# A change to a kernel

A Trainium2 kernel in Tile for eight cores. Each change is traced through the code before it is run; then its result is given, and at the end why.

## The reference

~~~python
import math
import jax, jax.numpy as jnp
from jax import lax
import numpy as np
D_MODEL = 1024
BATCH = 1
SEQ = 512
DEPTH = 1
CHUNK = 64
MIX_A_WIDTH = D_MODEL // 2
MIX_B_WIDTH = D_MODEL - MIX_A_WIDTH
A_GROUPS = 8
A_GROUP_DIM = MIX_A_WIDTH // A_GROUPS
A_BLOCK = 128
B_HEADS = 8
B_HEAD_DIM = MIX_B_WIDTH // B_HEADS
B_LEFT_CHUNKS = 8
B_BAND = (B_LEFT_CHUNKS + 1) * CHUNK
REL_CLIP = 128
PEER_HEADS = 8
PEER_NKEYS = 128
PEER_EXPERTS = PEER_NKEYS * PEER_NKEYS
PEER_QDIM = 256
PEER_HALF = PEER_QDIM // 2
PEER_TOPK = 16
PEER_TOKEN_BLOCK = 128
IN_COLS = 2 * MIX_A_WIDTH + 3 * MIX_B_WIDTH
EPS = 1e-6
NEG_INF = -1e30
kernel_name = "hybrid_gmlp_chunkattn_peer_block"
def rms_norm(x, g):
    xf = x.astype(jnp.float32)
    y = xf * lax.rsqrt(jnp.mean(xf * xf, axis=-1, keepdims=True) + EPS)
    return (y * g.astype(jnp.float32)).astype(x.dtype)
def gmlp_spatial_gating(u, v, norm_g, w_s, b_s):
    bsz, s, _ = u.shape
    u = jax.nn.gelu(u)
    v = rms_norm(jax.nn.gelu(v), norm_g)
    nblk = s // A_BLOCK
    v = v.reshape(bsz, nblk, A_BLOCK, A_GROUPS, A_GROUP_DIM)
    pos = jnp.arange(A_BLOCK)
    mask = (pos[None, :] // CHUNK) <= (pos[:, None] // CHUNK)
    w = jnp.where(mask[None], w_s, jnp.zeros_like(w_s)).astype(v.dtype)
    sp = jnp.einsum('gij,bnjgc->bnigc', w, v) + b_s.T.astype(v.dtype)[None, None, :, :, None]
    return u * sp.reshape(bsz, s, MIX_A_WIDTH)
def banded_chunk_attention(q, k, v, q_g, k_g, rel_bias):
    bsz, s, _ = q.shape
    nc = s // CHUNK
    pad = B_LEFT_CHUNKS * CHUNK
    q = rms_norm(q.reshape(bsz, nc, CHUNK, B_HEADS, B_HEAD_DIM), q_g)
    k = rms_norm(k.reshape(bsz, s, B_HEADS, B_HEAD_DIM), k_g)
    v = v.reshape(bsz, s, B_HEADS, B_HEAD_DIM)
    padw = ((0, 0), (pad, 0), (0, 0), (0, 0))
    kp = jnp.pad(k, padw).reshape(bsz, nc + B_LEFT_CHUNKS, CHUNK, B_HEADS, B_HEAD_DIM)
    vp = jnp.pad(v, padw).reshape(bsz, nc + B_LEFT_CHUNKS, CHUNK, B_HEADS, B_HEAD_DIM)
    band_idx = jnp.arange(nc)[:, None] + jnp.arange(B_LEFT_CHUNKS + 1)[None, :]
    kb = kp[:, band_idx].reshape(bsz, nc, B_BAND, B_HEADS, B_HEAD_DIM)
    vb = vp[:, band_idx].reshape(bsz, nc, B_BAND, B_HEADS, B_HEAD_DIM)
    scores = jnp.einsum('bcihd,bcjhd->bhcij', q, kb).astype(jnp.float32) * (B_HEAD_DIM ** -0.5)
    qi = jnp.arange(CHUNK)[:, None] + pad
    kj = jnp.arange(B_BAND)[None, :]
    rel_idx = jnp.clip(qi - kj, -REL_CLIP, REL_CLIP) + REL_CLIP
    bias = rel_bias.astype(jnp.float32)[:, rel_idx]
    valid = kj >= (pad - jnp.arange(nc)[:, None] * CHUNK)
    scores = scores + bias[None, :, None]
    scores = jnp.where(valid[None, None, :, None, :], scores, NEG_INF)
    p = jax.nn.softmax(scores, axis=-1).astype(v.dtype)
    out = jnp.einsum('bhcij,bcjhd->bcihd', p, vb)
    return out.reshape(bsz, s, MIX_B_WIDTH)
def peer_ffn(x, w_query, sub_keys, expert_u, expert_v):
    bsz, s, d = x.shape
    tokens = x.reshape(-1, PEER_TOKEN_BLOCK, d)
    def block(xb):
        q = (xb @ w_query).reshape(PEER_TOKEN_BLOCK, PEER_HEADS, 2, PEER_HALF)
        sc = jnp.einsum('thpd,hpkd->thpk', q, sub_keys).astype(jnp.float32)
        s_top, i_top = lax.top_k(sc, PEER_TOPK)
        cand = s_top[:, :, 0, :, None] + s_top[:, :, 1, None, :]
        cand_idx = i_top[:, :, 0, :, None] * PEER_NKEYS + i_top[:, :, 1, None, :]
        cand = cand.reshape(PEER_TOKEN_BLOCK, PEER_HEADS, PEER_TOPK * PEER_TOPK)
        cand_idx = cand_idx.reshape(PEER_TOKEN_BLOCK, PEER_HEADS, PEER_TOPK * PEER_TOPK)
        best, pos = lax.top_k(cand, PEER_TOPK)
        eidx = jnp.take_along_axis(cand_idx, pos, axis=-1)
        g = jax.nn.softmax(best, axis=-1)
        u = jnp.take(expert_u, eidx, axis=0)
        h = jax.nn.gelu(jnp.einsum('thkd,td->thk', u, xb))
        vv = jnp.take(expert_v, eidx, axis=0)
        return jnp.einsum('thk,thkd->td', (g * h.astype(jnp.float32)).astype(xb.dtype), vv)
    return lax.map(block, tokens).reshape(bsz, s, d)
def setup_float32(seed: int = 0) -> dict:
    key = jax.random.key(0)
    ks = jax.random.split(key, 16)
    f32 = jnp.float32
    nrm = lambda k, shape, sc: jax.random.normal(k, shape, f32) * sc
    return {
        "x": nrm(ks[0], (BATCH, SEQ, D_MODEL), 1.0),
        "ln_mix_g": 1.0 + nrm(ks[1], (DEPTH, D_MODEL), 0.02),
        "w_in": nrm(ks[2], (DEPTH, D_MODEL, IN_COLS), D_MODEL ** -0.5),
        "gmlp_norm_g": 1.0 + nrm(ks[3], (DEPTH, MIX_A_WIDTH), 0.02),
        "gmlp_w_s": nrm(ks[4], (DEPTH, A_GROUPS, A_BLOCK, A_BLOCK), A_BLOCK ** -0.5),
        "gmlp_b_s": 1.0 + nrm(ks[5], (DEPTH, A_GROUPS, A_BLOCK), 0.1),
        "q_norm_g": 1.0 + nrm(ks[6], (DEPTH, B_HEAD_DIM), 0.02),
        "k_norm_g": 1.0 + nrm(ks[7], (DEPTH, B_HEAD_DIM), 0.02),
        "rel_bias": nrm(ks[8], (DEPTH, B_HEADS, 2 * REL_CLIP + 1), 0.1),
        "w_out": nrm(ks[9], (DEPTH, D_MODEL, D_MODEL), D_MODEL ** -0.5),
        "ln_ffn_g": 1.0 + nrm(ks[10], (DEPTH, D_MODEL), 0.02),
        "peer_w_query": nrm(ks[11], (DEPTH, D_MODEL, PEER_HEADS * PEER_QDIM), D_MODEL ** -0.5),
        "peer_sub_keys": nrm(ks[12], (DEPTH, PEER_HEADS, 2, PEER_NKEYS, PEER_HALF), PEER_HALF ** -0.5),
        "peer_u": nrm(ks[13], (DEPTH, PEER_EXPERTS, D_MODEL), D_MODEL ** -0.5),
        "peer_v": nrm(ks[14], (DEPTH, PEER_EXPERTS, D_MODEL), 0.1),
    }
def reference_float32(x, ln_mix_g, w_in, gmlp_norm_g, gmlp_w_s, gmlp_b_s, q_norm_g, k_norm_g, rel_bias,
              w_out, ln_ffn_g, peer_w_query, peer_sub_keys, peer_u, peer_v):
    a0, a1 = MIX_A_WIDTH, 2 * MIX_A_WIDTH
    q0, k0, v0 = a1, a1 + MIX_B_WIDTH, a1 + 2 * MIX_B_WIDTH
    for l in range(DEPTH):
        xn = rms_norm(x, ln_mix_g[l])
        proj = xn @ w_in[l]
        a_out = gmlp_spatial_gating(proj[..., :a0], proj[..., a0:a1],
                                    gmlp_norm_g[l], gmlp_w_s[l], gmlp_b_s[l])
        b_out = banded_chunk_attention(proj[..., q0:k0], proj[..., k0:v0], proj[..., v0:],
                                       q_norm_g[l], k_norm_g[l], rel_bias[l])
        x = x + jnp.concatenate([a_out, b_out], axis=-1) @ w_out[l]
        x = x + peer_ffn(rms_norm(x, ln_ffn_g[l]), peer_w_query[l], peer_sub_keys[l],
                         peer_u[l], peer_v[l])
    return x
_drawn_inputs = setup_float32
def setup_float32(seed=0):
    import zlib
    import numpy as np
    out = dict(_drawn_inputs(seed))
    spreads = {}
    factors = {'ln_mix_g': 3.742,
     'gmlp_norm_g': 23.152,
     'q_norm_g': 8.0,
     'k_norm_g': 8.0,
     'rel_bias': 23.138,
     'ln_ffn_g': 64.0,
     'gmlp_b_s': 3.573}
    for name, (base, spread) in spreads.items():
        noise = np.random.default_rng([zlib.crc32(name.encode()), seed]).standard_normal(out[name].shape)
        drawn = base * np.exp(spread * noise) if base else spread * noise
        out[name] = __import__('jax').numpy.asarray(drawn.astype(out[name].dtype))
    for name, factor in factors.items():
        out[name] = (out[name] * factor).astype(out[name].dtype)
    return out
def setup_inputs():
    return {k: jnp.asarray(v).astype(jnp.bfloat16) for k, v in setup_float32(0).items()}
def reference(**inputs):
    out = reference_float32(**{k: v.astype(jnp.float32) for k, v in inputs.items()})
    return jax.tree.map(lambda v: v.astype(jnp.bfloat16), out)
~~~

## The kernel

This version passes the check below. Parts that the changes do not touch are left out, as marked.

~~~python
import collections
import contextlib
import concourse.bass as bass
from concourse import mybir
F32 = mybir.dt.float32
BF = mybir.dt.bfloat16
FR = mybir.dt.float32r
FH = mybir.dt.float16
U32 = mybir.dt.uint32
I32 = mybir.dt.int32
AF = mybir.ActivationFunctionType
ALU = mybir.AluOpType
AX = mybir.AxisListType
ET = mybir.EngineType
GROUPS = [list(range(8))]
EPS = 1e-6
NT = 3
NEG = -1e30
STARTS = [0, 16, 24, 29, 33, 36, 38, 40] + list(range(42, 50))
COUNTS = [16, 8, 5, 4, 3, 2, 2, 2]
def input_shard_spec():
    c = ("core_a", "core_b", "hbm")
    return {
        "gmlp_norm_g": (None, c),
        "gmlp_w_s": (None, c, None, None),
        "gmlp_b_s": (None, c, None),
        "rel_bias": (None, c, None),
        "peer_w_query": (None, None, c),
        "peer_sub_keys": (None, c, None, None, None),
        "peer_u": (None, c, None),
        "peer_v": (None, c, None),
    }
def kernel(tc, ins, outs):
    with tc.manual_schedule(engines={ET.PE, ET.Activation, ET.DVE, ET.SP}):
        _body(tc, ins, outs)
def _body(tc, ins, outs):
    nc = tc.nc
    V, S, P, T, Y = nc.vector, nc.scalar, nc.gpsimd, nc.tensor, nc.sync
    ordered = []
    def exchange(out, in_, stream, behind=(), **kw):
        block = nc.cur_bb.bb.instructions
        n = len(block)
        with tc.collective(replica_groups=GROUPS, shared_outs=[out], sems=1, stream=stream) as cc:
            (sem,) = cc.sems
            inc = cc.remote_dma_broadcast_einops(out, in_, remote_sem=sem, **kw)
            cc.wait_inc(sem, inc, acquire=[out])
        for first in behind:
            after(first, next(i for i in block[n:] if i.engine == ET.Pool), "ahead of the exchange on its engine")
        mine = [i for i in block[n:] if i.engine == ET.Pool]
        if ordered:
            dep = mybir.DependencyInfo(mybir.DependencyClass.NoSync, mybir.DependencyReason.SCHED_ONLY)
            tc.add_manual_dep(mine[0], ordered[-1].name, dep, reason="exchanges go out in this order")
            ordered[:] = mine[-1:]
        return block[-1]
    def inst(i):
        return i if isinstance(i, mybir.Instruction) else i.ins
    def after(first, then, reason):
        tc.add_manual_dep(inst(then), inst(first).name, mybir.DependencyInfo(mybir.DependencyClass.Sync, mybir.DependencyReason.DATA), reason=reason)
    with contextlib.ExitStack() as st:
        sb = st.enter_context(tc.tile_pool(name="sb", bufs=1))
        tk = st.enter_context(tc.tile_pool(name="tk", bufs=1))
        ps = st.enter_context(tc.tile_pool(name="ps", bufs=1, space=bass.MemoryType.PSUM))
        dr = st.enter_context(tc.tile_pool(name="dr", bufs=1, space=bass.MemoryType.DRAM))
        def psA(shape, dt, name):
            return ps.tile(shape, dt, name=name, tag="A", bufs=2)
        def psB(shape, dt, name):
            return ps.tile(shape, dt, name=name, tag="B", bufs=2)
        def psC(shape, dt, name):
            return ps.tile(shape, dt, name=name, tag="C", bufs=2)
        def psU(shape, dt, name):
            return ps.tile(shape, dt, name=name, tag="U", bufs=2)
        early = contextlib.ExitStack()
        er = early.enter_context(tc.tile_pool(name="early", bufs=1))
        first = contextlib.ExitStack()
        fr = first.enter_context(tc.tile_pool(name="first", bufs=1, side="right"))
        fill = collections.deque()
        def F(engines):
            for e in engines:
                if fill:
                    fill.popleft()(e)
        pid = S.partition_id()
        idb = sb.tile([128, 128], BF, name="idb")
        P.memset(idb[:], 1.0)
        P.affine_select(out=idb[:], in_=idb[:], pattern=[[-1, 128]], compare_op=ALU.is_equal, fill=0.0, base=0, channel_multiplier=1)
        flip = er.tile([128, 128], BF, name="flip")
        P.memset(flip[:], 1.0)
        P.affine_select(out=flip[:], in_=flip[:], pattern=[[1, 128]], compare_op=ALU.is_equal, fill=0.0, base=-127, channel_multiplier=1)
        vecs = sb.tile([32, 128], BF, name="vecs")
        V.memset(vecs[:], 0.0)
        x = [er.tile([128, 1024], BF, name="xin", tag="big", bufs=8) for _ in range(4)]
        def load_x(a):
            Y.dma_start(out=x[a][:], in_=ins["x"][0][128 * a:128 * a + 128, :])
        win = fr.tile([128, 8, 5, 64], BF, name="win")
        def load_w(eng, index, j):
            eng.dma_start(
                out=win[:, :, j, :],
                in_=ins["w_in"][0][:, bass.ds(index * 64 + 512 * j, 64)].rearrange("(k p) c -> p k c", p=128),
            )
        for j in (2, 3, 4):
            load_w(S, pid, j)
        rb = er.tile([1, 257], BF, name="rb")
# ... lines 102 to 104 left out
        dum = sb.tile([1, 8], F32, name="dum")
        V.memset(dum[:], 0.0)
        S.activation(out=dum[:, 0:1], in_=dum[:, 1:2], func=AF.Gelu_apprx_tanh)
# ... lines 108 to 110 left out
        ones = sb.tile([32, 128], F32, name="ones")
        V.memset(ones[:], 1.0)
        eps = sb.tile([128, 2], F32, name="eps")
        V.memset(eps[:, 0:1], EPS)
        V.memset(eps[:, 1:2], 1.0)
        onesb = sb.tile([128, 128], BF, name="onesb")
        V.memset(onesb[:], 1.0)
        pw = sb.tile([128, 8], F32, name="pw")
        V.memset(pw[:], -0.5)
        idz = sb.tile([32, 64], BF, name="idz")
        V.memset(idz[:], 0.0)
        V.tensor_copy(idz[:, 0:32], idb[0:32, 0:32])
        cst = sb.tile([128, 2, 16], BF, name="cst")
        for j in range(16):
            V.memset(cst[:, 0, j:j + 1], float(STARTS[j]))
            V.memset(cst[:, 1, j:j + 1], float(STARTS[j] - (STARTS[j - 1] if j else 0)))
        sel = sb.tile([128, 3, 16], BF, name="sel")
        V.memset(sel[:], 0.0)
        with nc.allow_low_precision(reason="sum of one-hots"):
            V.tensor_reduce(out=sel[:, 1, :], in_=idb[:].rearrange("p (r t) -> p t r", t=16), axis=AX.X, op=ALU.add)
        erow = er.tile([1, 640], BF, name="erow")
        V.memset(erow[:, 639:640], 0.0)
# ... lines 133 to 135 left out
        escr = dr.tile([1, 640], BF, name="escr")
# ... lines 137 to 139 left out
        wsr = er.tile([128, 128], BF, name="wsr")
        Y.dma_start(out=wsr[:], in_=ins["gmlp_w_s"][0, 0])
        sk = er.tile([128, 2, 128], BF, name="sk")
        gvb = er.tile([128, 64], BF, name="gvb")
        Y.dma_start(out=gvb[:], in_=ins["gmlp_norm_g"][0].partition_broadcast(128))
        UT = sb.tile([128, 16, 8, 128], BF, name="UT")
        for i in range(NT):
            Y.dma_start_transpose(out=UT[:, i], in_=ins["peer_u"][0][128 * i:128 * i + 128, :])
            if i == 0:
                biasr = er.tile([128, 512], BF, name="biasr")
# ... lines 150 to 156 left out
        idf = sb.tile([128, 128], F32, name="idf")
        P.tensor_copy(idf[:], idb[:])
        idr = sb.tile([128, 128], FR, name="idr")
        P.tensor_copy(idr[:], idf[:])
        warm = psA([128, 8, 128], BF, "warm")
        def dummy(n):
            for i in range(n):
                T.transpose(warm[:, i % 8, :], idb[:], idb[:])
        dummy(18)
        def warmup(n):
            w = psU([128, 8, 128], BF, "u_p")
            for i in range(n):
                T.transpose(w[:, i % 8, :], idb[:], idb[:])
        gcol = sb.tile([128, 32], F32, name="gcol")
        def rsqrt_mean(out, ss, n):
            V.tensor_scalar(out=out, in0=ss, scalar1=1.0 / n, scalar2=EPS, op0=ALU.mult, op1=ALU.add)
            return P.tensor_tensor(out=out, in0=out, in1=pw[0:out.shape[0], 0:out.free_size()], op=ALU.pow)
        def rsqrt_act(out, ss, n):
            S.activation(out=out, in_=ss, func=AF.Ln, scale=1.0 / n, bias=eps[0:out.shape[0], 0:1])
            return S.activation(out=out, in_=out, func=AF.Exp, scale=-0.5)
        def warm_a(n):
            w = psA([128, 8, 128], BF, "u_a")
            for i in range(n):
                T.transpose(w[:, i % 8, :], idb[:], idb[:])
        wp = fr.tile([128, 8, 5, 64], FR, name="wp")
        for j in (2, 3, 4):
            P.tensor_copy(wp[:, :, j, :], win[:, :, j, :])
        def cast_w(j):
            S.activation(out=wp[:, :, j, :], in_=win[:, :, j, :], func=AF.Copy)
        ssx = er.tile([128, 4], F32, name="ssx")
        rx = er.tile([128, 4], F32, name="rx")
        junk = er.tile([128, 1024], BF, name="junk")
        uvg = er.tile([128, 4, 2, 64], F32, name="uvg")
        qkv = er.tile([128, 4, 3, 64], F32, name="qkv")
        va = er.tile([128, 4, 64], BF, name="va")
        ssv = [er.tile([128, 2], F32, name=f"ssv{h}") for h in range(2)]
        ssvr = [er.tile([128, 8, 2], F32, name=f"ssvr{h}") for h in range(2)]
        xT = [fr.tile([128, 8, 256], FR, name=f"xT{h}") for h in range(2)]
        xts = {}
        def transpose_x(a):
            xts[a] = psB([128, 8, 128], BF, "xt_p")
            for k in range(8):
                T.transpose(xts[a][:, k, :], x[a][:, 128 * k:128 * k + 128], idb[:])
        def evac_x(a, k0=0, k1=8):
            h, j = a // 2, a % 2
            V.tensor_tensor(out=xT[h][:, k0:k1, 128 * j:128 * j + 128], in0=xts[a][:, k0:k1, :], in1=gcol[:, k0:k1].unsqueeze(2).to_broadcast([128, k1 - k0, 128]), op=ALU.mult)
        def evac_x_act(a):
            h, j = a // 2, a % 2
            for k in range(8):
                S.activation(out=xT[h][:, k, 128 * j:128 * j + 128], in_=xts[a][:, k, :], func=AF.Copy, scale=gcol[:, k:k + 1])
        def square_x(a):
            return S.activation(out=junk[:], in_=x[a][:], func=AF.Square, accum_out=ssx[:, a:a + 1])
        pps = {}
        def project_part(a, pool, name, j0, j1):
            h, j = a // 2, a % 2
            pp = pool([128, 512], F32, name)
            for k in range(8):
                T.matmul(pp[:, 0:64 * (j1 - j0)], lhsT=xT[h][:, k, 128 * j:128 * j + 128], rhs=wp[:, k, j0:j1, :].rearrange("p j c -> p (j c)"), start=(k == 0), stop=(k == 7))
            return pp
        def project_qkv(a):
            pps[a, 1] = project_part(a, psU, "qkv_p", 2, 5)[:, 0:192]
        def project_uv(a):
            pps[a, 0] = project_part(a, psA, "uv_p", 0, 2)[:, 0:128]
        def project(a):
            pp = project_part(a, psA, "proj_p", 0, 5)
            pps[a, 0], pps[a, 1] = pp[:, 0:128], pp[:, 128:320]
        def proj_act(a):
            h, j = a // 2, a % 2
            S.activation(out=uvg[:, a, :, :].rearrange("p j c -> p (j c)"), in_=pps[a, 0], func=AF.Gelu_apprx_tanh, scale=rx[:, a:a + 1])
            S.activation(out=junk[:, 0:64], in_=uvg[:, a, 1, :], func=AF.Square, accum_out=ssv[h][:, j:j + 1])
        def gelu_half1():
            w = junk[:].bitcast(F32)[:, 0:256]
            u = uvg[:, 2:4, :, :].rearrange("p a j c -> p (a j c)")
            V.tensor_tensor(out=w, in0=u, in1=u, op=ALU.mult)
            V.tensor_scalar(out=w, in0=w, scalar1=0.044715, scalar2=1.0, op0=ALU.mult, op1=ALU.add)
            V.tensor_tensor(out=w, in0=w, in1=u, op=ALU.mult)
            S.activation(out=w, in_=w, func=AF.Exp, scale=-2 * 0.7978845608028654)
            S.activation(out=w, in_=w, func=AF.Ln, bias=eps[:, 1:2])
            S.activation(out=w, in_=w, func=AF.Exp, scale=-1.0)
        def gelu_half1_end():
            w = junk[:].bitcast(F32)[:, 0:256]
            u = uvg[:, 2:4, :, :].rearrange("p a j c -> p (a j c)")
            V.tensor_tensor(out=u, in0=w, in1=u, op=ALU.mult)
        def gelu_half1_sums():
            for j in range(2):
                S.activation(out=junk[:, 512:576], in_=uvg[:, 2 + j, 1, :], func=AF.Square, accum_out=ssv[1][:, j:j + 1])
        def proj_x(a):
            V.tensor_scalar(out=uvg[:, a, :, :].rearrange("p j c -> p (j c)"), in0=pps[a, 0], scalar1=rx[:, a:a + 1], scalar2=-7.5, op0=ALU.mult, op1=ALU.max)
        def proj_dve(a):
            V.tensor_scalar(out=qkv[:, a, :, :].rearrange("p j c -> p (j c)"), in0=pps[a, 1], scalar1=rx[:, a:a + 1], scalar2=None, op0=ALU.mult)
        gqk = er.tile([64, 1], F32, name="gqk")
        gm1 = er.tile([128, 1], F32, name="gm1")
        gm2 = er.tile([1, 1], F32, name="gm2")
        wT = er.tile([128, 128], FR, name="wT")
        kyT = er.tile([128, 2, 128], FR, name="kyT")
        gmax = sb.tile([128, 1], F32, name="gmax")
        gsc = er.tile([128, 8], F32, name="gsc")
        ginv = er.tile([128, 1], F32, name="ginv")
        cps = {}
        def consts_a():
            gcol2_p = psC([128, 32], BF, "gcol2_p")
            T.transpose(gcol2_p[:], vecs[:], idb[0:32, 0:32])
            V.tensor_copy(gcol[:, 8:32], gcol2_p[:, 8:32])
            V.tensor_tensor(out=gqk[:], in0=gcol[0:64, 17:18], in1=gcol[0:64, 18:19], op=ALU.mult)
            V.tensor_reduce(out=gm1[:], in_=gcol[:, 8:16], axis=AX.X, op=ALU.max, apply_absolute_value=True)
        def consts_w():
            wt_p = psC([128, 128], BF, "wt_p")
            T.transpose(wt_p[:], wsr[:], idb[:])
            V.tensor_copy(wT[:], wt_p[:])
            V.memset(wT[64:128, 0:64].bitcast(F32), 0.0)
        def consts_b():
            gm_p = psC([1, 128], F32, "gm_p")
            T.transpose(gm_p[:], gm1[:], idf[:])
            V.tensor_reduce(out=gm2[:], in_=gm_p[:], axis=AX.X, op=ALU.max)
        def consts_d():
            sk_p = psC([128, 2, 128], BF, "sk_p")
            T.transpose(sk_p[:, 0, :], sk[:, 0, :], idb[:])
            T.transpose(sk_p[:, 1, :], sk[:, 1, :], idb[:])
            V.tensor_copy(kyT[:], sk_p[:])
        def consts_c():
            gmx_p = psC([128, 1], F32, "gmx_p")
            T.matmul(gmx_p[:], lhsT=ones[0:1, :], rhs=gm2[:], start=True, stop=True)
            V.tensor_scalar(out=gmax[:], in0=gmx_p[:], scalar1=1e-30, scalar2=None, op0=ALU.max)
            V.reciprocal(ginv[:], gmax[:])
            V.tensor_scalar(out=gsc[:], in0=gcol[:, 8:16], scalar1=ginv[:], scalar2=None, op0=ALU.mult)
        xo = []
        def load_small():
            Y.dma_start(out=sk[:], in_=ins["peer_sub_keys"][0, 0].rearrange("h k d -> k h d"))
            for h in range(2):
                xh = er.tile([32, 1024], BF, name=f"xo{h}")
                for j in range(2):
                    Y.dma_start(out=xh[16 * j:16 * j + 16, :], in_=ins["x"][0][bass.ds(pidy * 16 + 128 * (2 * h + j), 16), :])
                xo.append(xh)
        wo = er.tile([128, 8, 1024], BF, name="wo")
        wq = er.tile([128, 8, 256], BF, name="wq")
        def load_wo(pieces, then=None):
            for i, hf in pieces:
                d = Y.dma_start(
                    out=wo[64 * hf:64 * hf + 64, 4 * i:4 * i + 4, :],
                    in_=ins["w_out"][0][512 * hf + 256 * i:512 * hf + 256 * i + 256, :].rearrange("(r p) d -> p r d", p=64),
                )
                if then is not None:
                    after(then, d, "the exchange goes first")
        def load_wq(then):
            d = Y.dma_start(out=wq[:], in_=ins["peer_w_query"][0].rearrange("(k p) c -> p k c", p=128))
            after(then, d, "the exchange goes first")
        U = []
        def load_u(n, then=None):
            for _ in range(min(n, 16 - NT - len(U))):
                i = NT + len(U)
                ui = er.tile([128, 1024], BF, name="ui", tag="big", bufs=8)
                d = Y.dma_start(out=ui[:], in_=ins["peer_u"][0][128 * i:128 * i + 128, :])
                if then is not None:
                    after(then, d, "the exchange goes first")
                U.append(ui)
        def ut(i):
            def f(eng):
                u_p = psU([128, 8, 128], BF, "u_p")
                for k in range(8):
                    T.transpose(u_p[:, k, :], U[i - NT][:, 128 * k:128 * k + 128], idb[:])
                if eng == "v":
                    V.tensor_copy(UT[:, i], u_p[:])
                else:
                    S.activation(out=UT[:, i], in_=u_p[:], func=AF.Copy)
            return f
        for i in range(NT, 16):
            fill.append(ut(i))
        kT = er.tile([64, 512], FR, name="kT")
        rq, kn, qT, qkps = {}, {}, {}, {}
        pows = []
        kTs, pTs = [], []
        def norm_a(h):
            t0, t1 = 2 * h, 2 * h + 2
            sq = er.tile([128, 2, 2, 64], F32, name="sq", bufs=2)
            V.tensor_tensor(out=sq[:], in0=qkv[:, t0:t1, 0:2, :], in1=qkv[:, t0:t1, 0:2, :], op=ALU.mult)
            r = er.tile([128, 2, 2], F32, name="rqk", bufs=2)
            V.tensor_reduce(out=r[:].rearrange("p j a -> p a j"), in_=sq[:], axis=AX.X, op=ALU.add)
            if h == 0:
                V.tensor_scalar(out=r[:], in0=r[:], scalar1=1.0 / 64.0, scalar2=EPS, op0=ALU.mult, op1=ALU.add)
                for j in (1, 0):
                    pows.append(P.tensor_tensor(out=r[:, j, :], in0=r[:, j, :], in1=pw[:, 0:2], op=ALU.pow))
            else:
                rsqrt_act(r[:], r[:], 64.0)
            rq[h] = r
            qk_p = (psB if h else psC)([64, 2, 256], F32, "qk_p")
            for j in range(2):
                T.transpose(qk_p[:, 0, 128 * j:128 * j + 128], qkv[:, t0 + j, 0, :], idf[:])
            qkps[h] = qk_p
        def norm_q(h):
            q = er.tile([64, 256], FR, name="qT", bufs=2)
            V.tensor_scalar(out=q[:], in0=qkps[h][:, 0, :], scalar1=gqk[:], scalar2=0.125, op0=ALU.mult, op1=ALU.mult)
            qT[h] = q
        def norm_v(h):
            V.tensor_copy(va[:, 2 * h:2 * h + 2], qkv[:, 2 * h:2 * h + 2, 2, :])
        def norm_b(h):
            t0, t1 = 2 * h, 2 * h + 2
            kn[h] = kk = er.tile([128, 2, 64], F32, name="kn", bufs=2)
            V.tensor_tensor(out=kk[:], in0=qkv[:, t0:t1, 1, :], in1=rq[h][:, 1, :].unsqueeze(2).to_broadcast([128, 2, 64]), op=ALU.mult)
        def norm_c(h):
            kk = kn[h]
            for j in range(2):
                T.transpose(qkps[h][:, 1, 128 * j:128 * j + 128], kk[:, j, :], idf[:])
            kTs.append(S.activation(out=kT[:, 256 * h:256 * h + 256], in_=qkps[h][:, 1, :], func=AF.Copy))
        mix = [er.tile([128, 2, 128], F32, name=f"mix{h}") for h in range(2)]
        sps, prs, dens, maxes = {}, {}, {}, []
        def att_s(a):
            h, j = a // 2, a % 2
            n = 128 * (a + 1)
            s_p = (psB if h else psA)([128, 512], F32, "s_p")
            T.matmul(s_p[:, 0:n], lhsT=qT[h][:, 128 * j:128 * j + 128], rhs=kT[:, 0:n], start=True, stop=True)
            sps[a] = s_p
        def att_max(a):
            h, j = a // 2, a % 2
            n = 128 * (a + 1)
            ss = er.tile([128, 512], F32, name="ss", bufs=2)
            V.scalar_tensor_tensor(out=ss[:, 0:n], in0=sps[a][:, 0:n], scalar=rq[h][:, 0, j:j + 1], in1=bias[:, 512 - n:512], op0=ALU.mult, op1=ALU.add)
            nmx = er.tile([128, 1], F32, name="nmx", bufs=2)
            den = er.tile([128, 1], F32, name="den", bufs=2)
            maxes.append(V.tensor_reduce(out=nmx[:], in_=ss[:, 0:n], axis=AX.X, op=ALU.max, negate=True))
            pr = er.tile([128, 512], BF, name="pr", bufs=2)
            S.activation(out=pr[:, 0:n], in_=ss[:, 0:n], func=AF.Exp, bias=nmx[:], accum_out=den[:])
            prs[a], dens[a] = pr, den
        def att_t(a):
            pT_p = (psB if a >= 2 else psU)([128, 4, 128], BF, "pT_p")
            for i in range(a + 1):
                T.transpose(pT_p[:, i, :], prs[a][:, 128 * i:128 * i + 128], idb[:])
            pT = er.tile([128, 4, 128], BF, name="pT", bufs=2)
            pTs.append(V.tensor_copy(pT[:, 0:a + 1, :], pT_p[:, 0:a + 1, :]))
            rden = er.tile([128, 1], F32, name="rden", bufs=2)
            V.reciprocal(rden[:], dens[a][:])
            prs[a], dens[a] = pT, rden
        def att_o(a):
            h, j = a // 2, a % 2
            o_p = psC([128, 64], F32, "o_p")
            for i in range(a + 1):
                T.matmul(o_p[:], lhsT=prs[a][:, i, :], rhs=va[:, i, :], start=(i == 0), stop=(i == a))
            V.tensor_scalar(out=mix[h][:, j, 64:128], in0=o_p[:], scalar1=dens[a][:], scalar2=None, op0=ALU.mult)
        rvs, vns, vgs = {}, {}, {}
        def gate_g(h):
            vg = er.tile([128, 2, 64], F32, name="vg", bufs=1)
            V.tensor_tensor(out=vg[:], in0=uvg[:, 2 * h:2 * h + 2, 1, :], in1=gvb[:].unsqueeze(1).to_broadcast([128, 2, 64]), op=ALU.mult)
            vgs[h] = vg
        def gate_a(h):
            rv = er.tile([128, 2], F32, name="rv", bufs=2)
            V.tensor_reduce(out=rv[:], in_=ssvr[h][:].rearrange("p r f -> p f r"), axis=AX.X, op=ALU.add)
            rsqrt_act(rv[:], rv[:], 512.0)
            rvs[h] = rv
        def gate_b(h):
            vn = er.tile([128, 2, 64], FR, name="vn", bufs=2)
            V.tensor_tensor(out=vn[:], in0=vgs[h][:], in1=rvs[h][:].unsqueeze(2).to_broadcast([128, 2, 64]), op=ALU.mult)
            vns[h] = vn
        def gate_c(h):
            t0, t1 = 2 * h, 2 * h + 2
            vn = vns[h]
            sp_p = psC([128, 2, 64], F32, "sp_p")
            T.matmul(sp_p[:].rearrange("p a c -> p (a c)"), lhsT=wT[:], rhs=vn[:].rearrange("p a c -> p (a c)"), start=True, stop=True)
            V.scalar_tensor_tensor(out=mix[h][:, :, 0:64], in0=sp_p[:], scalar=gcol[:, 16:17], in1=uvg[:, t0:t1, 0, :], op0=ALU.add, op1=ALU.mult)
        mR = {}
        mixdone = []
        got_m = []
        def mix_t(h):
            m_p = (psB if h else psC)([128, 2, 128], F32, "m_p")
            for j in range(2):
                T.transpose(m_p[:, j, :], mix[h][:, j, :], idf[:])
            mT = er.tile([128, 8, 2, 2, 16], BF, name=f"mT{h}")
            m_v = m_p[:].rearrange("p a (s t) -> p s a t", t=16)
            V.tensor_copy(mT[:, :, 0], m_v)
            mixdone.append(V.tensor_tensor(out=mT[:, :, 1], in0=m_v, in1=mT[:, :, 0], op=ALU.subtract))
            m = er.tile([128, 8, 64], BF, name=f"mR{h}")
            got_m.append(exchange(m[:], mT[:].rearrange("p s h a t -> p s (h a t)"), "m", rearrange="R p S f -> S p R f", behind=(pows[1],)))
            mR[h] = m
        got_x = {}
        x1ps = {}
        x1n = {}
        x1T, xa, xgs, r1s, sqs = {}, {}, {}, {}, {}
        def x1_a(h):
            x1_p = psC([128, 8, 2, 32], F32, "x1_p")
            for r in range(-1, 8):
                for k in range(8):
                    if r < 0:
                        T.matmul(x1_p[:, k, :, :].rearrange("p h t -> p (h t)"), lhsT=xo[h][:, 128 * k:128 * k + 128], rhs=idz[:], start=(k == 0), stop=False)
                    else:
                        T.matmul(x1_p[:, k, :, :].rearrange("p h t -> p (h t)"), lhsT=wo[:, r, 128 * k:128 * k + 128], rhs=mR[h][:, r, :], start=False, stop=(r == 7 and k == 7))
            x1ps[h] = x1_p
        def x1_e(h):
            x1_p = x1ps[h]
            x1 = er.tile([128, 8, 32], FR, name=f"x1T{h}")
            with nc.allow_low_precision(reason="sum of two, rounded as the tensor engine reads it"):
                V.tensor_reduce(out=x1[:], in_=x1_p[:].rearrange("p k h t -> p k t h"), axis=AX.X, op=ALU.add)
            sqx = er.tile([128, 8, 32], BF, name="sqx", bufs=2)
            S.activation(out=sqx[:], in_=x1[:].bitcast(F32), func=AF.Square)
            xg = er.tile([128, 8, 32], F32, name="xg", bufs=1)
            V.tensor_tensor(out=xg[:], in0=x1[:].bitcast(F32), in1=gsc[:].unsqueeze(2).to_broadcast([128, 8, 32]), op=ALU.mult)
            x1T[h] = x1
            xgs[h], sqs[h] = xg, sqx
        def x1_n(h):
            x1n[h] = sb.tile([32, 1024], F32, name=f"x1n{h}")
            for dh in range(2):
                n_p = psC([32, 512], F32, "n_p")
                for k in range(4):
                    T.matmul(n_p[:, 128 * k:128 * k + 128], lhsT=x1T[h][:, 4 * dh + k, :], rhs=idr[:], start=True, stop=True)
                S.activation(out=x1n[h][:, 512 * dh:512 * dh + 512], in_=n_p[:], func=AF.Copy)
        def x1_bc0():
            ss_p = psC([128, 32], F32, "ss_p")
            for k in range(8):
                T.matmul(ss_p[:], lhsT=onesb[:], rhs=sqs[0][:, k, :], start=(k == 0), stop=(k == 7))
            r1 = er.tile([128, 32], F32, name="r1b")
            rsqrt_act(r1[:], ss_p[:], 1024.0)
            xb = er.tile([128, 8, 32], FH, name="xb0")
            xah = sb.tile([128, 8, 8, 32], FH, name="xa0")
            for i in range(2):
                k0, k1 = 4 * i, 4 * i + 4
                V.tensor_tensor(out=xb[:, k0:k1], in0=xgs[0][:, k0:k1], in1=r1[:].unsqueeze(1).to_broadcast([128, 4, 32]), op=ALU.mult)
                got_x[i] = exchange(xah[:, :, k0:k1, :].rearrange("p r k t -> p r (k t)"), xb[:, k0:k1].rearrange("p k t -> p (k t)"), "xX"[i], repeat="R p f -> S p R f", behind=(pows[1],))
            xa[0] = xah
        def x1_b(h):
            ssx_p = psC([32, 1], F32, "ssx_p")
            for k in range(8):
                T.matmul(ssx_p[:], lhsT=sqs[h][:, k, :], rhs=onesb[:, 0:1], start=(k == 0), stop=(k == 7))
            r1 = er.tile([32, 1], F32, name="r1", bufs=2)
            rsqrt_mean(r1[:], ssx_p[:], 1024.0)
            r1s[h] = r1
        def x1_c(h):
            dg = er.tile([32, 32], F32, name="dg", bufs=2)
            V.tensor_scalar(out=dg[:], in0=idf[0:32, 0:32], scalar1=r1s[h][:], scalar2=None, op0=ALU.mult)
            return dg
        def x1_d(h, dg):
            r1_p = psC([128, 32], F32, "r1_p")
            T.matmul(r1_p[:], lhsT=ones[:], rhs=dg[:], start=True, stop=True)
            xb = er.tile([128, 8, 32], FH, name=f"xb{h}")
            V.tensor_tensor(out=xb[:], in0=xgs[h][:], in1=r1_p[:].unsqueeze(1).to_broadcast([128, 8, 32]), op=ALU.mult)
            xah = sb.tile([128, 8, 8, 32], FH, name=f"xa{h}")
            exchange(xah[:].rearrange("p r k t -> p r (k t)"), xb[:].rearrange("p k t -> p (k t)"), "x", repeat="R p f -> S p R f", behind=(pows[1],))
            xa[h] = xah
        sc = {}
        qlast = []
        def query(h):
            qq_p = psA([128, 2, 256], F32, "qq_p")
            for k in range(8):
                for hf in range(2):
                    m = T.matmul(qq_p[:, hf, :], lhsT=wq[:, k, 128 * hf:128 * hf + 128], rhs=xa[h][:, :, k, :].rearrange("p r (a t) -> p a r t", a=2), start=(k == 0 and hf == 0), stop=(k == 7 and hf == 1))
            qq = er.tile([128, 2, 256], FR, name="qq", bufs=1)
            if h == 0:
                V.tensor_scalar(out=qq[:], in0=qq_p[:], scalar1=gmax[:], scalar2=None, op0=ALU.mult)
            else:
                S.activation(out=qq[:], in_=qq_p[:], func=AF.Copy, scale=gmax[:])
            return qq
        def scores(h, qq):
            sch = sb.tile([128, 2, 2, 128], F32, name=f"sc{h}")
            sc_p = psC([128, 2, 2, 128], F32, "sc_p")
            for j in range(2):
                for hf in range(2):
                    m = T.matmul(sc_p[:, j, hf, :], lhsT=qq[:, hf, 128 * j:128 * j + 128], rhs=kyT[:, hf, :], start=True, stop=True)
            S.activation(out=sch[:], in_=sc_p[:], func=AF.Copy)
            sc[h] = sch
            qlast.append(m)
        hT = [sb.tile([128, 16, 2, 128], BF, name=f"hT{h}") for h in range(2)]
        H = collections.deque()
        hp = [None]
        def h_unit(h, i):
            def f():
                if i % 2 == 0:
                    hp[0] = psA([128, 2, 256], F32, "h_p")
                for k in range(8):
                    T.matmul(hp[0][:, i % 2, :], lhsT=UT[:, i, k, :], rhs=xa[h][:, :, k, :].rearrange("p r (a t) -> p a r t", a=2), start=(k == 0), stop=(k == 7))
                if i % 2 == 1:
                    S.activation(out=hT[h][:, i - 1:i + 1].rearrange("p i a t -> p i (a t)"), in_=hp[0][:], func=AF.Gelu_apprx_tanh, scale=gmax[:])
            return f
        for h in range(2):
            for i in range(16):
                H.append((h, i, h_unit(h, i)))
        lead = [3]
        def G(n=1):
            for _ in range(min(n, len(H))):
                h, i, f = H.popleft()
                if fill and 16 - len(fill) <= i + lead[0]:
                    F("s")
                f()
        tks, sls = {}, {}
        def topk_a(h):
            v16 = tk.tile([128, 2, 2, 16], F32, name="v16", bufs=2)
            ix = tk.tile([128, 2, 16, 2], U32, name="ix", bufs=2)
            rows = [(a, hf) for a in range(2) for hf in range(2)]
            tmps = {}
            for step in range(5):
                for a, hf in rows:
# ... lines 543 to 546 left out
                    elif step == 1:
                        tmps[a, hf] = tk.tile([128, 128], F32, name="tmp", bufs=4)
# ... lines 549 to 553 left out
                    elif step == 3:
                        V.max_index(ix[:, hf, 0:8, a], v16[:, a, hf, 0:8], row)
                        yield
                    else:
                        V.max_index(ix[:, hf, 8:16, a], v16[:, a, hf, 8:16], tmps[a, hf][:])
                        yield
            tks[h] = (v16, ix)
        def topk_b(h):
            v16, ix = tks[h]
            cand = tk.tile([128, 2, 50], F32, name="cand", bufs=2)
            for j, n in enumerate(COUNTS):
                V.tensor_tensor(out=cand[:, :, STARTS[j]:STARTS[j] + n], in0=v16[:, :, 1, 0:n], in1=v16[:, :, 0, j:j + 1].to_broadcast([128, 2, n]), op=ALU.add)
                yield
            V.tensor_tensor(out=cand[:, :, 42:50], in0=v16[:, :, 0, 8:16], in1=v16[:, :, 1, 0:1].to_broadcast([128, 2, 8]), op=ALU.add)
            yield
            best = tk.tile([128, 2, 16], F32, name="best", bufs=2)
            pos = tk.tile([128, 16, 2], U32, name="pos", bufs=2)
            tmp = tk.tile([128, 2, 50], F32, name="tmpc", bufs=2)
# ... lines 572 to 574 left out
            ixb = tk.tile([128, 2, 16, 2], BF, name="ixb", bufs=2)
# ... lines 576 to 580 left out
            di0 = tk.tile([128, 16, 2], BF, name="di0", bufs=2)
# ... lines 582 to 593 left out
            ee = tk.tile([128, 2, 16], F32, name="ee", bufs=2)
# ... lines 595 to 597 left out
        def softmax_exp(h):
            ee = tks[h][3]
            S.activation(out=ee[:], in_=ee[:], func=AF.Tanh, scale=0.5)
        def topk_c(h):
            ixb, di0, pos, th = tks[h]
            ee = tk.tile([128, 2, 16], F32, name="ee2", bufs=2)
            V.tensor_scalar(out=ee[:], in0=th[:], scalar1=-1.0, scalar2=1.0, op0=ALU.mult, op1=ALU.add)
            yield
            V.reciprocal(ee[:], ee[:])
            yield
            V.scalar_tensor_tensor(out=ee[:], in0=th[:], scalar=1.0, in1=ee[:], op0=ALU.add, op1=ALU.mult)
            yield
            posb = tk.tile([128, 32], BF, name="posb", bufs=2)
            V.tensor_copy(posb[:], pos[:].rearrange("p k a -> p (k a)"))
            yield
            slot = tk.tile([128, 3, 2, 16], BF, name="slot", bufs=2)
            ge = tk.tile([128, 16, 32], BF, name="ge", bufs=1)
            V.tensor_tensor(out=ge[:], in0=posb[:].unsqueeze(1).to_broadcast([128, 16, 32]), in1=cs[:, 0], op=ALU.is_ge)
            yield
            m12 = tk.tile([128, 16, 2, 32], BF, name="m12", bufs=1)
# ... lines 618 to 621 left out
            for w in (8, 4, 2, 1):
                V.tensor_tensor(out=m12[:, 0:w], in0=m12[:, 0:w], in1=m12[:, w:2 * w], op=ALU.add)
                yield
            k2 = tk.tile([128, 32], BF, name="k2", bufs=2)
# ... lines 626 to 629 left out
            m3 = tk.tile([128, 16, 32], BF, name="m3", bufs=1)
# ... lines 631 to 633 left out
            es = tk.tile([128, 2], F32, name="es", bufs=2)
            V.tensor_reduce(out=es[:], in_=ee[:], axis=AX.X, op=ALU.add)
            yield
            V.tensor_tensor(out=m3v, in0=m3v, in1=ixb[:, 1].unsqueeze(2).to_broadcast([128, 16, 16, 2]), op=ALU.mult)
# ... lines 638 to 640 left out
            for w in (8, 4, 2, 1):
                V.tensor_tensor(out=m3[:, 0:w], in0=m3[:, 0:w], in1=m3[:, w:2 * w], op=ALU.add)
                yield
                if w == 8:
# ... lines 645 to 650 left out
        def slots(h):
            slot = sls[h]
            ssend = tk.tile([16, 3, 8, 2, 16], BF, name="ssend", bufs=1)
# ... lines 654 to 659 left out
            sr = tk.tile([128, 3, 32], BF, name=f"srecv{h}")
            got_s = exchange(sr[:], ssend[:].rearrange("k q s a t -> k q (s a t)"), "s", rearrange="R k q (S t) -> S (R k) q t", behind=(mixdone[0],))
            srecv[h] = sr
            return got_s
        wrs, cr = {}, {}
        def w_prep(h):
            i1 = tk.tile([128, 32], I32, name="i1", bufs=2)
            V.tensor_copy(i1[:], srecv[h][:, 0, :])
            yield
            lo = tk.tile([128, 32], I32, name="lo", bufs=2)
            V.tensor_scalar(out=lo[:], in0=i1[:], scalar1=15, scalar2=None, op0=ALU.bitwise_and)
            yield
            hi = tk.tile([128, 32], I32, name="hi", bufs=2)
            V.tensor_scalar(out=hi[:], in0=i1[:], scalar1=4, scalar2=None, op0=ALU.logical_shift_right)
            yield
            lohi = tk.tile([128, 2, 32], BF, name="lohi", bufs=2)
# ... lines 676 to 679 left out
            Rr = tk.tile([128, 16, 4, 8], BF, name="Rr", bufs=1)
            V.tensor_tensor(out=Rr[:], in0=lohi[:, 0].rearrange("p (g t) -> p g t", t=8).unsqueeze(1).to_broadcast([128, 16, 4, 8]), in1=iot[:, 0:16, :].unsqueeze(2).to_broadcast([128, 16, 4, 8]), op=ALU.is_equal)
            yield
            Cg = tk.tile([128, 8, 4, 8], BF, name="Cg", bufs=1)
            V.tensor_tensor(out=Cg[:], in0=lohi[:, 1].rearrange("p (g t) -> p g t", t=8).unsqueeze(1).to_broadcast([128, 8, 4, 8]), in1=iot[:, 0:8, :].unsqueeze(2).to_broadcast([128, 8, 4, 8]), op=ALU.is_equal)
            yield
            V.tensor_tensor(out=Cg[:], in0=Cg[:], in1=srecv[h][:, 2, :].rearrange("p (g t) -> p g t", t=8).unsqueeze(1).to_broadcast([128, 8, 4, 8]), op=ALU.mult)
            yield
            cr[h] = (Cg, Rr)
        ws_t = {}
        ab = {}
        def w_onehots(h, g):
            Cg, Rr = cr[h]
            A = lt.tile([128, 8, 16, 8], BF, name="A", bufs=3)
            Bm = lt.tile([128, 128, 8], BF, name="Bm", bufs=3)
            V.tensor_tensor(out=Bm[:], in0=srecv[h][:, 1, 8 * g:8 * g + 8].unsqueeze(1).to_broadcast([128, 128, 8]), in1=iot[:], op=ALU.is_equal)
            yield
            V.tensor_tensor(out=A[:], in0=Cg[:, :, g, :].unsqueeze(2).to_broadcast([128, 8, 16, 8]), in1=Rr[:, :, g, :].unsqueeze(1).to_broadcast([128, 8, 16, 8]), op=ALU.mult)
            ab[h, g] = (A, Bm)
            yield
        def w_mm(h, g):
            a = 2 * h + g // 2
            if g % 2 == 0:
                ws_t[a] = lt.tile([128, 8, 16, 16], BF, name="ws", bufs=2)
                wrs[a] = lt.tile([128, 8, 16, 16], BF, name="wr", bufs=4)
            A, Bm = ab[h, g]
            Av = A[:].rearrange("p c r t -> p (c r) t")
            for hh in range(2):
                w_p = psB([128, 4, 128], F32, "w_p")
                for t in range(4):
                    T.matmul(w_p[:, t, :], lhsT=Bm[:, :, 4 * hh + t], rhs=Av[:, :, 4 * hh + t], start=True, stop=True)
                o = 8 * (g % 2) + 4 * hh
                S.activation(out=ws_t[a][:].rearrange("p c i t -> p (c i) t")[:, :, o:o + 4], in_=w_p[:].rearrange("p t i -> p i t"), func=AF.Copy)
            if g % 2 == 1:
                exchange(wrs[a][:].rearrange("p c i t -> p c (i t)"), ws_t[a][:].rearrange("p c i t -> p c (i t)"), "w", rearrange="R p S f -> S p R f")
        def weight(a):
            h, j = a // 2, a % 2
            for i4 in range(4):
                hv = hT[h][:, 4 * i4:4 * i4 + 4, j, :].rearrange("p i (r t) -> p i r t", t=16)
                V.tensor_tensor(out=hv, in0=hv, in1=wrs[a][:, :, 4 * i4:4 * i4 + 4, :].rearrange("p r i t -> p i r t"), op=ALU.mult)
                yield
        def weave(*gens):
            gens = list(gens)
            while gens:
                for g in list(gens):
                    if next(g, None) is None and g.gi_frame is None:
                        gens.remove(g)
        def chain(*gens):
            for g in gens:
                yield from g
        def v_block(a, c, n, between=()):
            h, j = a // 2, a % 2
            y_p = psA([128, 512], F32, "y_p")
            between = dict(between)
            for i in range(16):
                if i in between:
                    between[i]()
                T.matmul(y_p[:, 0:n], lhsT=hT[h][:, i, j, :], rhs=VV[:, i, c:c + n], start=(i == 0), stop=(i == 15))
            ys = lt.tile([128, 512], BF, name="ys", bufs=2)
            S.activation(out=ys[:, 0:n], in_=y_p[:, 0:n], func=AF.Copy)
            yr = lt.tile([128, 512], BF, name="yr", bufs=3)
            exchange(yr[:, 0:n], ys[:, 0:n], "y", rearrange="R (S t) f -> S (R t) f")
            return yr
        def finish(a, c, n, yr):
            h, j = a // 2, a % 2
            o_p = psC([32, 512], F32, "fin_p")
            T.matmul(o_p[:, 0:n], lhsT=sel[:, 1 - j:3 - j, :].rearrange("p z t -> p (z t)"), rhs=yr[:, 0:n], start=True, stop=True)
            ob = lt.tile([32, 512], BF, name="ob", bufs=2)
            V.tensor_tensor(out=ob[:, 0:n], in0=o_p[:, 0:n], in1=x1n[h][:, c:c + n], op=ALU.add)
            of = lt.tile([128, 512], BF, name="of", bufs=2)
            exchange(of[:, 0:n], ob[16 * j:16 * j + 16, 0:n], "o", repeat="R p f -> S (R p) f")
            Y.dma_start(out=outs[0][0][128 * a:128 * a + 128, c:c + n], in_=of[:, 0:n])
        prev = []
        blocks = [(a, 512 * dh, 512) for a in range(4) for dh in range(2)][:-1] + [(3, 512, 256), (3, 768, 256)]
        def v_blocks(count, between=None):
            for _ in range(min(count, len(blocks))):
                a, c, n = blocks.pop(0)
                ends = [(9 if n == 512 else 14, lambda: finish(*prev.pop(0)))] if prev else []
                yr = v_block(a, c, n, ends if between is None else between)
                prev.append((a, c, n, yr))
        transpose_x(0)
        gcol_p = psC([128, 8], BF, "gcol_p")
        T.transpose(gcol_p[:], vecs[0:8, :], idb[0:8, 0:8])
        V.tensor_copy(gcol[:, 0:8], gcol_p[:])
        evac_x(0)
        transpose_x(1)
        evac_x(1)
        square_x(0)
        square_x(1)
        cast_w(0)
        cast_w(1)
        rsqrt_mean(rx[:, 0:2], ssx[:, 0:2], 1024.0)
        square_x(2)
        square_x(3)
        dummy(28)
        project_qkv(0)
        project_qkv(1)
        proj_dve(0)
        proj_dve(1)
        consts_a()
        project_uv(0)
        project_uv(1)
        norm_a(0)
        transpose_x(2)
        proj_act(0)
        bias_p = psU([128, 512], F32, "bias_p")
        T.matmul(bias_p[:], lhsT=flip[:], rhs=biasr[:], start=True, stop=True)
        proj_act(1)
        bias = er.tile([128, 512], BF, name="bias")
        S.activation(out=bias[:], in_=bias_p[:], func=AF.Copy)
        transpose_x(3)
        load_wo([(0, 0)])
        load_small()
        got_n = exchange(ssvr[0][:], ssv[0][:], "n", repeat="R p f -> S p R f", behind=(pows[1],))
        norm_q(0)
        norm_b(0)
        norm_c(0)
        S.preload_act_table_set("natural_log_exp_and_others")
        consts_w()
        norm_v(0)
        warmup(6)
        V.memset(bias[0:64, 448:512], NEG)
        att_s(0)
        att_s(1)
        warmup(16)
# ... lines 805 to 837 left out
        gelu_half1_sums()
        got_n = exchange(ssvr[1][:], ssv[1][:], "n", repeat="R p f -> S p R f", behind=(mixdone[0],))
        norm_b(1)
        norm_q(1)
# ... lines 842 to 845 left out
        vp = st.enter_context(tc.tile_pool(name="vp", bufs=1, side="right", reuse_waits="tile"))
# ... lines 847 to 857 left out
        S.activation(out=dum[:, 4:5], in_=dens[3][0:1, :], func=AF.Gelu_apprx_tanh)
# ... lines 859 to 872 left out
        VV = vp.tile([128, 16, 1024], BF, name="VV")
        vd = []
        def load_v():
            for i in range(16):
                d = Y.dma_start(out=VV[:, i, :], in_=ins["peer_v"][0][128 * i:128 * i + 128, :])
                after(got_s if i < 3 else vd[i - 3], d, "the slots come first, then three loads in flight")
                vd.append(d)
        io_i = sb.tile([128, 128], I32, name="io_i")
        late = P.iota(io_i[:], pattern=[[1, 128]], base=0, channel_multiplier=0)
        after(mixdone[1], late, "off the first part's way")
        iot = sb.tile([128, 128, 8], BF, name="iot")
        P.tensor_copy(iot[:], io_i[:].unsqueeze(2).to_broadcast([128, 128, 8]))
        cs = sb.tile([128, 2, 16, 32], BF, name="cs")
        late = P.tensor_copy(cs[:], cst[:].unsqueeze(3).to_broadcast([128, 2, 16, 32]))
        after(mixdone[1], late, "off the first part's way")
        def topk_bc(h):
            yield from topk_b(h)
            softmax_exp(h)
            yield from topk_c(h)
        def step(gen, n):
            for _ in range(n):
                next(gen, None)
        weave(topk_a(0))
        G(1)
# ... lines 897 to 904 left out
        G(1)
        dg = x1_c(1)
        step(rest, 4)
        x1_d(1, dg)
        G(3)
        weave(rest)
        qq1 = query(1)
        G(1)
        scores(1, qq1)
        G(1)
        got_s = slots(0)
        x1_n(1)
        G(1)
        while fill:
            F("s")
            G(1)
        load_v()
        early.close()
        lt = st.enter_context(tc.tile_pool(name="late", bufs=1, reuse_waits="tile"))
        top = topk_a(1)
        for _ in range(4):
            next(top)
        weave(top, chain(w_prep(0), *[w_onehots(0, g) for g in range(4)]))
        G(4)
        for g in range(4):
            w_mm(0, g)
            G(1)
        weave(topk_b(1))
        softmax_exp(1)
        weave(topk_c(1), weight(0))
        G(6)
        ordered.append(inst(slots(1)))
        G(len(H))
        weave(w_prep(1))
        weave(w_onehots(1, 0))
        weave(w_onehots(1, 1))
        weave(w_onehots(1, 2))
        v_blocks(1, between=[(11, lambda: w_mm(1, 0))])
        weave(w_onehots(1, 3))
        weave(weight(1))
        v_blocks(1, between=[(3, lambda: w_mm(1, 1)), (9, lambda: w_mm(1, 2)), (15, lambda: w_mm(1, 3))])
        v_blocks(1)
        weave(weight(2))
        v_blocks(1)
        weave(weight(3))
        v_blocks(len(blocks))
        while prev:
            finish(*prev.pop(0))
~~~

## The check

Each version is built for the chip and then run in the instruction-level simulator with its race detector on. The run must end, and the outputs must be finite and agree with the reference within bounds. A version can fail by a data race, a semaphore race, a deadlock, NaN or inf, wrong values, a read of memory that it has not written, or a refusal by the build. The simulator fills memory that was never written with NaN and refuses most reads of bytes that still belong to an earlier tile. Tile gives a tile its slot at its first write; tiles of one tag take their slots in the order in which the code first writes them, while other ready work may be reordered; a deadlock over slots is found when the kernel is built.

## Change 1, to the kernel above

~~~diff
--- before.py
+++ after.py
@@ -727,7 +727,7 @@
         def chain(*gens):
             for g in gens:
                 yield from g
-        def v_block(a, c, n, between=()):
+        def v_block(a, c, n, between=(), yr=None, o=0):
             h, j = a // 2, a % 2
             y_p = psA([128, 512], F32, "y_p")
             between = dict(between)
@@ -737,24 +737,26 @@
                 T.matmul(y_p[:, 0:n], lhsT=hT[h][:, i, j, :], rhs=VV[:, i, c:c + n], start=(i == 0), stop=(i == 15))
             ys = lt.tile([128, 512], BF, name="ys", bufs=2)
             S.activation(out=ys[:, 0:n], in_=y_p[:, 0:n], func=AF.Copy)
-            yr = lt.tile([128, 512], BF, name="yr", bufs=3)
-            exchange(yr[:, 0:n], ys[:, 0:n], "y", rearrange="R (S t) f -> S (R t) f")
+            if yr is None:
+                yr = lt.tile([128, 512], BF, name="yr", bufs=3)
+            exchange(yr[:, o:o + n], ys[:, 0:n], "y", rearrange="R (S t) f -> S (R t) f")
             return yr
-        def finish(a, c, n, yr):
+        def finish(a, c, n, yr, parts=(0, 512)):
             h, j = a // 2, a % 2
-            o_p = psC([32, 512], F32, "fin_p")
-            T.matmul(o_p[:, 0:n], lhsT=sel[:, 1 - j:3 - j, :].rearrange("p z t -> p (z t)"), rhs=yr[:, 0:n], start=True, stop=True)
             ob = lt.tile([32, 512], BF, name="ob", bufs=2)
-            V.tensor_tensor(out=ob[:, 0:n], in0=o_p[:, 0:n], in1=x1n[h][:, c:c + n], op=ALU.add)
+            for p, q in zip(parts, parts[1:]):
+                o_p = psC([32, 512], F32, "fin_p")
+                T.matmul(o_p[:, p:q], lhsT=sel[:, 1 - j:3 - j, :].rearrange("p z t -> p (z t)"), rhs=yr[:, p:q], start=True, stop=True)
+                V.tensor_tensor(out=ob[:, p:q], in0=o_p[:, p:q], in1=x1n[h][:, c + p:c + q], op=ALU.add)
             of = lt.tile([128, 512], BF, name="of", bufs=2)
             exchange(of[:, 0:n], ob[16 * j:16 * j + 16, 0:n], "o", repeat="R p f -> S (R p) f")
             Y.dma_start(out=outs[0][0][128 * a:128 * a + 128, c:c + n], in_=of[:, 0:n])
         prev = []
-        blocks = [(a, 512 * dh, 512) for a in range(4) for dh in range(2)][:-1] + [(3, 512, 256), (3, 768, 256)]
+        blocks = [(a, 512 * dh, 512) for a in range(4) for dh in range(2)]
         def v_blocks(count, between=None):
             for _ in range(min(count, len(blocks))):
                 a, c, n = blocks.pop(0)
-                ends = [(9 if n == 512 else 14, lambda: finish(*prev.pop(0)))] if prev else []
+                ends = [(9, lambda: finish(*prev.pop(0)))] if prev else []
                 yr = v_block(a, c, n, ends if between is None else between)
                 prev.append((a, c, n, yr))
         transpose_x(0)
@@ -947,6 +949,7 @@
         weave(weight(2))
         v_blocks(1)
         weave(weight(3))
-        v_blocks(len(blocks))
-        while prev:
-            finish(*prev.pop(0))
+        v_blocks(len(blocks) - 1)
+        yr = v_block(3, 512, 384, [(12, lambda: finish(*prev.pop(0)))])
+        v_block(3, 896, 128, yr=yr, o=384)
+        finish(3, 512, 512, yr, (0, 384, 512))
~~~

### Trace

1. The diff in order.
 - `v_block` gains `yr=None, o=0`. The exchange now lands in `yr[:, o:o + n]`, and a new `yr` tile (tag `yr`, 3 slots) is made only when none is passed.
 - `finish` gains `parts`. It loops over column ranges, with one `o_p` (PSUM tag C, 2 slots) per range, all written into one `ob`.
 - `blocks` goes from nine entries to eight of width 512, and `ends` always uses index 9.
 - The tail becomes `v_blocks(len(blocks) - 1)`, then two `v_block` calls of widths 384 and 128 into one `yr`, then one `finish` with `(0, 384, 512)`. The line `while prev:` and its body go.

2. Shapes in `v_block`. For the first tail call, a=3, c=512, n=384, o=0: `y_p[:, 0:384]` reads `VV[:, i, 512:896]`, and the exchange fills `yr[:, 0:384]`. For the second, c=896, n=128, o=384: `VV[:, i, 896:1024]` is read and `yr[:, 384:512]` is filled. Together they cover all 512 columns of the tile. `y_p` is 512 fp32, which is 2 KiB, so it sits in one bank. Every `y_p` accumulation starts with `start=(i == 0)` in its own tile. The shapes hold.

3. Are the two exchanges into one `yr` ordered against its readers? Each runs `cc.wait_inc(sem, inc, acquire=[out])` on its own range. In `finish`, the matmul for part 0 reads `yr[:, 0:384]` and the matmul for part 1 reads `yr[:, 384:512]`, so each range is written by the exchange that acquired it. The two write ranges are disjoint. The kernel already splits one destination tile between two exchanges in `x1_bc0` (`xah[:, :, k0:k1, :]`), on two streams. Here both use stream "y", which carries successive transfers in this code. Nothing printed shows an unordered pair.

4. `finish` with parts. With the default `(0, 512)` there is one trip, equal to the old code at n=512. Every `prev` entry now has n=512, since `blocks` holds only 512-wide entries, so the fixed 512 fits. With `(0, 384, 512)` there are two trips. The first writes `o_p[:, 0:384]` and `ob[:, 0:384]` from `x1n[1][:, 512:896]`. The second takes a fresh `o_p`, writes columns 384:512, and reads `x1n[1][:, 896:1024]`. Each `tensor_tensor` has one PSUM input, and the Trainium skill allows VectorE at most one PSUM tensor input, so the operands are legal. `ob[16:32, 0:512]` is complete before its exchange. This closes.

5. Slots of `yr`: three. Each block takes one slot and each `finish` is its last reader. How far `finish` lags decides both the slots and the coverage, so `prev` is followed by hand. Blocks are numbered B1=(0,0), B2=(0,512), B3=(1,0), B4=(1,512), B5=(2,0), B6=(2,512), B7=(3,0), B8=(3,512).
 - `v_blocks(1, between=[(11, ...)])`: B1, explicit `between`, no pop. `prev` = [B1].
 - `v_blocks(1, between=[(3, ...), (9, ...), (15, ...)])`: B2. `ends` is built, but `ends if between is None else between` takes `between`, so there is no pop. `prev` = [B1, B2].
 - `v_blocks(1)`: B3. At i=9 B1 is popped and finished, then B3 is appended. `prev` = [B2, B3].
 - `v_blocks(1)`: B4 finishes B2. `prev` = [B3, B4].
 - `v_blocks(len(blocks) - 1)`: four entries are left, so the count is 3. B5 finishes B3, B6 finishes B4, B7 finishes B5. `prev` = [B6, B7], and B8 stays in `blocks`.
 In this steady state each `yr` is made after the oldest `finish` has been issued, so three slots suffice; B8's tile takes the slot that B5 freed. No wait cycle over slots arises.

6. The tail with that state. The first call is `v_block(3, 512, 384, [(12, lambda: finish(*prev.pop(0)))])`. At i=12 it pops B6, leaving `prev` = [B7]. The second call, `v_block(3, 896, 128, yr=yr, o=384)`, passes no `between`, so nothing is popped. Then `finish(3, 512, 512, yr, (0, 384, 512))` finishes B8 directly from its arguments. Is there any later call that pops B7? The old `while prev: finish(*prev.pop(0))` was removed, and nothing printed follows. B7 = (3, 0, 512) stays in `prev`, and its `finish` is never traced.

7. What depended on that `finish`. The store `Y.dma_start(out=outs[0][0][128 * a:128 * a + 128, c:c + n], in_=of[:, 0:n])` is the only writer of `outs` in the printed code. With a=3, c=0, n=512 it would write rows 384 to 511, columns 0 to 511. The calls that are made cover B1 to B6 and B8. Those are rows 0 to 383 in full, and rows 384 to 511 only in columns 512 to 1023. A 128 x 512 rectangle of the output therefore receives no store. Each core runs the same Python, so no other core's instructions fill it either. The lines left out all come before the tail and before the `finish` calls counted here.

8. How this shows. B7's `yr` arrives and is acquired, but nobody reads it. That leaves no wait unmet: its exchange sends and waits as before, so there is no hang. No engine reads the unwritten output rectangle, so no on-chip read is refused. The comparison then looks at output memory that was never written, which the simulator fills with NaN. The finiteness condition fails before closeness matters.

9. Remaining places. `ys` and `of` have two slots each and the same one-exchange-per-use pattern. The matmul at i=12 inside an open `y_p` group writes a tag C tile, not the accumulating tag A tile, so no `start` clears its bank. Widths and space do not grow.

10. Weighing. The column-split `yr` and the two-part `finish` trace cleanly. The fault is the drain count: `prev` runs two deep, the tail pops once, and the loop that emptied it is gone. It holds on every schedule, because it is a matter of which instructions exist. The forecast is a run that ends with NaN in rows 384 to 511, columns 0 to 511 of the output. Finite wrong values would follow only if the output buffer started out filled with something else.

Verdict before the run: it produces NaN or inf (chance of passing: 3 in 100).

### Result

The version gave wrong values.

~~~text
AssertionError: relative error 3.573938e-01 > 2e-2
assert 0.3573938174034513 < 0.02
~~~

## Trying a fix

Step 6 found the fault: block (3, 0, 512) gets no `finish`. If the message's 3.573938e-01 is a norm ratio, its square, 0.128, is about the missing eighth of the output, read as zeros rather than NaN. The limit is 2e-2. The repair must drain `prev`.

~~~diff
--- before.py
+++ after.py
@@ -952,4 +952,4 @@
         v_blocks(len(blocks) - 1)
         yr = v_block(3, 512, 384, [(12, lambda: finish(*prev.pop(0)))])
-        v_block(3, 896, 128, yr=yr, o=384)
+        v_block(3, 896, 128, [(14, lambda: finish(*prev.pop(0)))], yr=yr, o=384)
         finish(3, 512, 512, yr, (0, 384, 512))
~~~

The added pop finishes (3, 0, 512) with the default parts, so all eight blocks are stored and `prev` ends empty. The `between` entry sits at index 14, as in the passing kernel's narrow blocks, and `o_p` uses tag C while `y_p` uses tag A. No tile or slot is added. What remains is a hidden fault in the two exchanges into one `yr`, whose column ranges are disjoint, so it weighs little. Chance of passing: 90 in 100.

The patched version passed the check.

The pass confirms that the missing `finish` was the whole fault this check could see; no chip ran the patched version. The patch cures it and keeps the shared `yr` and the two-part `finish`; the added pop stands ahead of the last `exchange` on stream "y". The forecast's "No tile or slot is added" is half true: the added `finish` makes an `o_p`, an `ob` and an `of`, in slots that exist already.

## Why change 1 failed

The deciding rule comes from the code: in the printed code the output is written only by the store in `finish`, so each block appended to `prev` needs its own pop. Before the change, `while prev:` emptied `prev` at any depth, which is what made the two calls with an explicit `between` harmless. A chip would be harmed too, since no instruction for that store exists in the failing version (not run).

The trace in hindsight. Steps 6 and 7 found the cause from the count in step 5. Step 8 went wrong: "The comparison then looks at output memory that was never written, which the simulator fills with NaN." It assumed that the NaN fill also covers the tensor behind `outs[0][0]`. The message gives a finite relative error, so the unstored rectangle read as finite values. The forecast of NaN in step 10 and the verdict fail with it. Step 8's "its exchange sends and waits as before" is also wrong about the wait: `cc.wait_inc` executes nothing there, and later reads or writes of the acquired `yr` range wait for the count. With B7's reader gone, the announced count is still waited for at the end of the kernel, and every core still sends in B7's exchange, so the count is reached and the conclusion that there is no hang stands. The check's sentence on memory never written, taken literally, suggested NaN, and no printed line shows what the output tensor holds beforehand.

What the code did settle was a missing store with no on-chip read of the gap. That leaves NaN or finite wrong values, decided only by the initial contents of the output. Step 10 named the finite alternative and ranked it second on that sentence alone. The share of the output could have been worked out beforehand: zeros over one eighth, with the energy spread about evenly and a norm ratio as the measure, give about sqrt(1/8), near 0.354. The count of `prev` and the slot of the last `yr` recount correctly, and the patched version's pass bears out steps 3 and 4 on the split `yr`.

To carry over. When a change replaces a loop that drains a queue by a fixed number of pops, count the queue's depth through every earlier call, including those that pop nothing. In this check an output region with no store showed up as finite wrong values, not NaN.
